# A change to a kernel

A Trainium2 kernel in raw Bass. Each change is traced through the code before it is run; then its result is given, and at the end why.

## The inputs

From the reference program:

~~~python
D_MODEL = 1024
BATCH = 1
SEQ = 256
DEPTH = 2
N_A_LAYERS = DEPTH // 2
N_B_LAYERS = DEPTH - N_A_LAYERS
N_DENSE_LAYERS = (DEPTH + 1) // 2
N_MOE_LAYERS = DEPTH // 2
A_HEADS = 8
A_HEAD_DIM = D_MODEL // A_HEADS
A_WIDTH = A_HEADS * A_HEAD_DIM
A_CHUNK = 32
B_HEADS = 16
B_KV_HEADS = 4
B_GROUP = B_HEADS // B_KV_HEADS
B_HEAD_DIM = D_MODEL // B_HEADS
CMP_BLOCK = 32
CMP_STRIDE = 16
CMP_HIDDEN = 256
SEL_BLOCK = 32
N_SELECT = 8
WINDOW = 512
Q_BLOCK = 64
N_BRANCH = 3
D_FF = 2816
N_EXPERTS = 8
TOP_K = 2
D_FF_EXPERT = 3584
NORM_EPS = 1e-6
SEL_BIG = 1e9
TINY = 1e-30
kernel_name = "yoco_hgrn2_nsa_moe_trunk"
_drawn_inputs = setup_inputs
def setup_inputs(seed: int = 0) -> dict:
    key = jax.random.key(seed)
    ks = jax.random.split(key, 25)
    dh = B_HEAD_DIM
    kv_cols = 6 * B_KV_HEADS * dh
    nsa_cols = B_HEADS * dh + N_BRANCH * B_HEADS
    return {
        "x": _normal(ks[0], (BATCH, SEQ, D_MODEL), 1.0),
        "norm_mix": 1.0 + _normal(ks[1], (DEPTH, D_MODEL), 0.02),
        "norm_ffn": 1.0 + _normal(ks[2], (DEPTH, D_MODEL), 0.02),
        "hgrn_w_in": _normal(ks[3], (N_A_LAYERS, D_MODEL, 4 * A_WIDTH), D_MODEL ** -0.5),
        "hgrn_w_out": _normal(ks[4], (N_A_LAYERS, A_WIDTH, D_MODEL), A_WIDTH ** -0.5),
        "hgrn_g_norm": 1.0 + _normal(ks[5], (N_A_LAYERS, A_HEAD_DIM), 0.02),
        "hgrn_lb_logits": _normal(ks[6], (N_A_LAYERS, A_WIDTH), 0.5),
        "kv_norm": 1.0 + _normal(ks[7], (D_MODEL,), 0.02),
        "kv_w": _normal(ks[8], (D_MODEL, kv_cols), D_MODEL ** -0.5),
        "cmp_pos_k": _normal(ks[9], (CMP_BLOCK, dh), 0.1),
        "cmp_w1_k": _normal(ks[10], (CMP_BLOCK * dh, CMP_HIDDEN), (CMP_BLOCK * dh) ** -0.5),
        "cmp_w2_k": _normal(ks[11], (CMP_HIDDEN, dh), CMP_HIDDEN ** -0.5),
        "cmp_pos_v": _normal(ks[12], (CMP_BLOCK, dh), 0.1),
        "cmp_w1_v": _normal(ks[13], (CMP_BLOCK * dh, CMP_HIDDEN), (CMP_BLOCK * dh) ** -0.5),
        "cmp_w2_v": _normal(ks[14], (CMP_HIDDEN, dh), CMP_HIDDEN ** -0.5),
        "k_norm": 1.0 + _normal(ks[15], (N_BRANCH, dh), 0.02),
        "nsa_w_in": _normal(ks[16], (N_B_LAYERS, D_MODEL, nsa_cols), D_MODEL ** -0.5),
        "nsa_w_out": _normal(ks[17], (N_B_LAYERS, B_HEADS * dh, D_MODEL), (B_HEADS * dh) ** -0.5),
        "nsa_q_norm": 1.0 + _normal(ks[18], (N_B_LAYERS, dh), 0.02),
        "ffn_w_gu": _normal(ks[19], (N_DENSE_LAYERS, D_MODEL, 2 * D_FF), D_MODEL ** -0.5),
        "ffn_w_down": _normal(ks[20], (N_DENSE_LAYERS, D_FF, D_MODEL), D_FF ** -0.5),
        "moe_router": _normal(ks[21], (N_MOE_LAYERS, D_MODEL, N_EXPERTS), D_MODEL ** -0.5),
        "moe_w_gu": _normal(ks[22], (N_MOE_LAYERS, N_EXPERTS, D_MODEL, 2 * D_FF_EXPERT), D_MODEL ** -0.5),
        "moe_w_down": _normal(ks[23], (N_MOE_LAYERS, N_EXPERTS, D_FF_EXPERT, D_MODEL), D_FF_EXPERT ** -0.5),
    }
def setup_inputs(seed=0):
    import zlib
    import numpy as np
    out = dict(_drawn_inputs(seed))
    spreads = {}
    factors = {'hgrn_g_norm': 3.165,
     'kv_norm': 5.166,
     'cmp_pos_k': 5.886,
     'k_norm': 4.073,
     'nsa_q_norm': 8.0,
     'cmp_pos_v': 7.895}
    for name, (base, spread) in spreads.items():
        noise = np.random.default_rng([zlib.crc32(name.encode()), seed]).standard_normal(out[name].shape)
        drawn = base * np.exp(spread * noise) if base else spread * noise
        out[name] = __import__('jax').numpy.asarray(drawn.astype(out[name].dtype))
    for name, factor in factors.items():
        out[name] = (out[name] * factor).astype(out[name].dtype)
    return out
~~~

## The kernel

This version passes the check below. Parts that the changes do not touch are left out, as marked.

~~~python
from contextlib import ExitStack
import concourse.bass as bass
import numpy as np
from concourse import mybir
F32 = mybir.dt.float32
F32R = mybir.dt.float32r
BF16 = mybir.dt.bfloat16
U8 = mybir.dt.uint8
I32 = mybir.dt.int32
ALU = mybir.AluOpType
ACT = mybir.ActivationFunctionType
AX = mybir.AxisListType
P = 128
T, D = 256, 1024
TB, KD = T // P, D // P
# ... lines 16 to 18 left out
FF, FFE, NE = 2816, 3584, 8
# ... lines 20 to 23 left out
ITEM = 4096
# ... lines 25 to 33 left out
HALF, RAWS, CHUNK = ITEM // 2, 22, 512
# ... lines 35 to 45 left out
DOWN_BANK = (6, 7, 2, 3)
GROUPS = (3, 2, 3, 3, 3, 2, 4, 2)
RANK = (0, 6, 2, 3, 4, 5, 1, 7)
LAST = NE - 1
BEFORE = tuple(sum(GROUPS[:p]) for p in range(NE + 1))
CAPS = tuple(32 * g for g in GROUPS)
BASE = tuple(32 * g for g in BEFORE[:NE])
MAIN = 32 * BEFORE[NE]
SPILL_G = 3
SPILL_Y = (6, 7, 0)
SPILL = T - min(CAPS)
SPILLS = NE * SPILL // (32 * SPILL_G)
ZEROS = (BASE[LAST], NE * SPILL)
WIDE = (384, 512)
COLS = (0, 4 * WIDE[0])
DEEP = (WIDE[0] // 32, WIDE[1] // 32)
# ... lines 62 to 68 stand in the diff
assert 4 * sum(WIDE) == FFE and SPILL % (32 * SPILL_G) == 0
C_ID, C_IOTA, C_TRI = 0, 128, 256
C_QPOS = 384
C_KPOS = C_QPOS + TB * NH * 2
C_CMASK = C_KPOS + TB * 2
C_CPOS = C_CMASK + TB * 32
C_TIE = C_CPOS + 2
C_HALF = C_TIE + 64
# ... lines 77 to 87 left out
def constants():
# ... lines 89 to 96 left out
    for tb in range(TB):
# ... lines 98 to 111 left out
    for q in range(NE):
        f[:, C_TBL + q] = BASE[q]
        f[:, C_TBL + NE + q] = CAPS[q]
        f[:, C_TBL + 3 * NE + q] = RANK[q]
        f[:, C_TBL + 2 * NE + q] = MAIN + SPILL * q - CAPS[q] - BASE[q]
# ... lines 117 to 132 left out
def trunk(nc, x, norm_mix, norm_ffn, hgrn_w_in, hgrn_w_out, hgrn_g_norm, kv_norm, kv_w,
# ... lines 134 to 136 left out
    with ExitStack() as ctx:
# ... lines 138 to 143 left out
        h = sb("h", [P, TB, D])
        at_xs = -(-nc.sbuf_base // 32) * 32
        xs = sb("xs", [P, TB, D])
# ... lines 147 to 157 left out
        bank = ctx.enter_context(nc.psum_tensor("bank", [P, 8, 512], F32))
        class Area:
            def __init__(self, at=0):
                self.at = at
            def __call__(self, *dims):
                n = int(np.prod(dims))
                v = arena[:, self.at:self.at + n]
                self.at += n
                assert self.at <= ARENA, self.at
                if len(dims) == 1:
                    return v
                names = "abcd"[:len(dims)]
                kw = {names[i]: dims[i] for i in range(1, len(dims))}
                return v.rearrange(f"p ({' '.join(names)}) -> p {' '.join(names)}", **kw)
        def over(name, shape, at):
            return nc.alloc_sbuf_tensor_at(name, shape, F32R, offset=at)
        def spill_part(r):
            return ring[:, 1 + r // 2, HALF * (r % 2):HALF * (r % 2) + HALF]
# ... lines 176 to 182 stand in the diff
                places.append((len(homes), 0, size))
                homes.append(arena[:, first:first + CHUNK * size])
                continue
            while end + size > LENGTHS[home]:
                home, end = (home + 1) % len(LENGTHS), 0
            places.append((home, end, end + size))
            end += size
        def ring_part(n):
            home, first, last = places[n]
            return homes[home][:, CHUNK * first:CHUNK * last]
        def part_before(n):
            home, first, last = places[n]
            there = [m for m in range(max(0, n - 40), n) if places[m][0] == home and places[m][1] < last and first < places[m][2]]
            return max(there + [n - RAWS]) if there or n >= RAWS else None
# ... lines 197 to 201 left out
        n_arena = [over(f"n_arena{n}", [P, QUART], at_arena + 4 * at) for n, at in enumerate((5632, 6656, 9600, 10624))]
# ... lines 203 to 206 left out
        A = Area()
# ... lines 208 to 210 left out
        a_v = A(TB, D)
        a_so = xT[:, 0:4, :].rearrange("p k t -> p (k t)").rearrange("p (g j t) -> p g j t", g=2, j=4)
        a_sg = ring[:, 5, 0:TB * D].rearrange("p (b n) -> p b n", b=TB)
# ... lines 214 to 216 left out
        A = Area(2 * N_GU * T)
        f_sl = A(4, 256)
        f_hm = A(2, TB, 256)
        A = Area()
# ... lines 221 to 226 left out
        b_cS = arena[:, A.at:A.at + 4 * P].rearrange("p (j t) -> p j t", j=4)
        b_cin = A(TB * D)[:, 0:CB * NG * NCMP].rearrange("p (j g c) -> p j g c", g=NG, c=NCMP)
        b_gate = A(TB, 48)
        U = A.at
# ... lines 231 to 242 left out
        A = Area(U + 2 * 8 * DA + 512)
# ... lines 244 to 246 left out
        A = Area()
# ... lines 248 to 253 left out
        m_P = A(TB, CAPS[0])
# ... lines 255 to 257 left out
        m_ov, m_in, m_good, m_last, m_mix, m_over, m_to = (A(2, TB) for _ in range(7))
        m_r7, m_w7 = A(TB), A(TB)
        m_PW = A(TB, 2, 4, 32)
        m_PT = A(2, T)
        m_x = A(4, 256)
        m_sl = A(4, 512)
        assert A.at <= 6144
        m_rT = arena[:, 6144:6144 + KD * T].rearrange("p (k t) -> p k t", k=KD)
        A = Area(8192)
        m_t = A(4, DEEP[0], 32), A(4, DEEP[1], 32)
        m_y = A(4, 256)
        A = Area(14848)
        m_h = A(2, 512)
        m_xt = xT[:].rearrange("p k t -> p (k t)").rearrange("p (w g b t) -> p w g b t", w=2, g=4, b=8)
        m_got = ((m_xt[:, 0, :, :, :].rearrange("p g b t -> p (g b t)"), m_x.rearrange("p g c -> p (g c)")),
                 (m_sl[:, 2:4, :].rearrange("p g c -> p (g c)"), m_t[1][:, 2:4, :, :].rearrange("p g b t -> p (g b t)")))
        assert sorted(SENT_FIRST) == list(range(RAWS)) and places[20][0] == 2 and places[21][0] == 3
        assert LAST % 2 and GROUPS[LAST] == 2 and DEEP[1] == 16
        flag = sb("flag", [P, 1], I32)
        m_idx = sb("m_idx", [P, 6 * TB], I32)
        m_exp = sb("m_exp", [P, NE], I32)
        b_zero = arena[:, U + 4096:U + 4096 + 512]
        x_rows = nc.dram_tensor("x_rows", [MAIN + NE * SPILL, D], F32, kind="Internal").ap()
        y_rows, z_rows = (nc.dram_tensor(name, [zero + 1, D], F32, kind="Internal").ap()
# ... lines 282 to 316 left out
        SIGNALS = {0: 1, 1: 2, 2: 3, 3: 4, 4: 5, 13: 6, 18: 0}
        part_full = [slot_full[SIGNALS[r]] if r in SIGNALS else sem(f"part_full{r}") for r in range(RAWS - 2)] + [x_in, gain_in]
        landed_before = [2 * len(range(SIGNALS[r], I_MOE, SLOTS)) if r in SIGNALS else 0 for r in range(RAWS - 2)] + [2, 6]
        w_free, spill_full = sem("w_free"), sem("spill_full")
        zero_made, rows_zero, idx_ready, x_put, x_full, pick_ps, rows_ready, xt_ready = (
            sem(n) for n in ("zero_made", "rows_zero", "idx_ready", "x_put", "x_full", "pick_ps", "rows_ready", "xt_ready"))
        e_ps, e_sl, e_h, e_t, y_ps, y_ready, y_out = (
            sem(n) for n in ("e_ps", "e_sl", "e_h", "e_t", "y_ps", "y_ready", "y_out"))
        y_got = [sem(f"y_got{tb}") for tb in range(TB)]
        PT_ready, sc_taken = (
            sem(n) for n in ("PT_ready", "sc_taken"))
# ... lines 328 to 330 left out
        S_SS, S_MS, S_RS = 0, 8, 16
# ... lines 332 to 349 left out
        def inverse(i, tb):
            at = S_SS + 3 * (2 * i + tb) + 2
            return small[:, at:at + 1]
# ... lines 353 to 358 left out
        def quarter_used(d):
            n, a = divmod(d, 4)
# ... lines 361 to 363 left out
        def quarter(d):
            s, a = (I_GU + d // 4) % SLOTS, slice(QUART * (d % 4), QUART * (d % 4) + QUART)
# ... lines 366 to 368 left out
        def n_quarter(s):
            i, a = n_item(s) % SLOTS, slice(QUART * (s % 4), QUART * (s % 4) + QUART)
# ... lines 371 to 385 left out
        def v_quarter(s):
            i, a = (4 + s // 4) % SLOTS, slice(QUART * (s % 4), QUART * (s % 4) + QUART)
            return ring[:, i, a], ring_lo[i][:, a], ring_lo[1 + s // 4][:, a]
        def o_quarter(s):
            i, a = 1 + s // 4, slice(QUART * (s % 4), QUART * (s % 4) + QUART)
            return ring[:, i, a], ring_lo[i][:, a], ring_lo[(6, 0)[s // 4]][:, a]
        def left(i):
# ... lines 393 to 405 left out
                return quarter_used(4 * (i - I_GU) + 3)
            if i < I_KV:
                return res_ps, 8
            if i < I_CMP:
                return q_ps, 4
            if i < I_Q:
                return hid_ps, 2
# ... lines 413 to 421 stand in the diff
        def bank_free(*turn):
            p, ph, g = turns[turns.index(turn) - 8]
            if ph == "P turned":
                return PT_ready, 1
# ... lines 426 to 444 stand in the diff
        def _(sp):
            sp.dma_start(h[:, 0, :], x[0, 0:P, :]).then_inc(x_in, 16)
            sp.dma_start(h[:, 1, :], x[0, P:T, :]).then_inc(x_in, 16)
            i = 0
            def load(parts):
                nonlocal i
                if i >= SLOTS:
                    sp.wait_ge(*left(i - SLOTS))
                for dst, src in parts:
                    sp.dma_start(dst, src).then_inc(slot_full[i % SLOTS], 16)
# ... lines 455 to 460 left out
            for part in (1, 0, 2, 3):
                for c in range(2):
                    load(columns(w, part * D + c * 512))
# ... lines 464 to 483 left out
            sp.wait_ge(zero_made, 1)
            for a in range(2):
                sp.dma_start(x_rows[0:MAIN, :].rearrange("(n p) c -> p n c", n=8)[:, :, 512 * a:512 * a + 512],
                             b_zero[0:MAIN // 8, :].unsqueeze(1).broadcast_to([MAIN // 8, 8, 512])).then_inc(rows_zero, 16)
            for rows, zero in zip((y_rows, z_rows), ZEROS):
                sp.dma_start(rows[zero:zero + 1, :].rearrange("p (a c) -> p a c", a=2),
# ... lines 490 to 493 left out
            def weights(dst, s, e):
                ph, n = phase_of(s)
                if ph < 4:
                    c, up = PHASES[ph]
                    c0 = up * FFE + COLS[c]
                    src = moe_w_gu[0, bass.ds(e, 1), :, c0:c0 + 4 * WIDE[c]].rearrange("o (p k) c -> p (o k) c", k=KD)
                    return sp.dma_start(dst[:, 0:4 * WIDE[c]], src[:, n, :])
                c = ph - 4
                src = moe_w_down[0, bass.ds(e, 1), COLS[c]:COLS[c] + P * DEEP[c], :].rearrange(
# ... lines 503 to 515 stand in the diff
                    sp.wait_ge(res_ps, 11)
                if n == 18:
                    sp.wait_ge(res_ps, 12)
                if n == 20:
# ... lines 520 to 526 stand in the diff
                sp.wait_ge(y_ps, BEFORE[NE])
                for i in range(SPILLS):
                    p = i * NE // SPILLS
                    e = sp.value_load(m_exp[0:1, p:p + 1], min_val=0, max_val=NE - 1)
                    for s in range(N_PART):
                        ph, n = phase_of(s)
                        if n == 0 and 1 <= ph <= 4:
                            sp.wait_ge(e_ps, E_ALL + 4 * SPILL_G * i + SPILL_G * ph)
                        if n == 0 and ph == 5:
                            sp.wait_ge(w_free, F_ALL + i + 1)
                        if n == 0 and ph == 0 and i:
                            sp.wait_ge(y_ps, BEFORE[NE] + SPILL_G * i)
                        weights(spill_part(n), s, e).then_inc(spill_full, 16)
                sp.wait_ge(h_ready, 13)
            for j in range(4):
                tb, half = divmod(j, 2)
                sp.wait_ge(sc_taken, j + 1)
                sp.dma_start(out[0, P * tb:P * tb + P, 512 * half:512 * half + 512],
                             h[:, tb, 512 * half:512 * half + 512]).then_inc(out_done, 16)
            sp.wait_ge(out_done, 64)
        @block.gpsimd
        def _(pool):
# ... lines 549 to 558 left out
            def norm(i):
                for tb in range(TB):
                    inverse_rms(S_SS + 3 * (2 * i + tb), 1, D, ss_ready, 2 * i + tb + 1, rs_ready)
# ... lines 562 to 590 left out
            def rows(block, r0, G, q):
                return block[r0, 256 * q:256 * q + 256].rearrange("(g t) c -> t g c", t=32)
            def bring(r0, G):
                for q in range(4):
                    pool.dma_start(m_x[32 * q:32 * q + 32, 0:G, :], rows(x_rows, r0, G, q)).then_inc(x_full, 16)
            def store(block, r0, G):
                for q in range(4):
                    pool.dma_start(rows(block, r0, G, q), m_y[32 * q:32 * q + 32, 0:G, :]).then_inc(y_out, 16)
# ... lines 599 to 604 left out
            def brought(first, block):
                for tb in range(TB):
                    for j in range(2):
                        n = first + TB * j + tb
                        pool.indirect_dma_start(m_got[tb][j], None, block,
                                                bass.IndirectOffsetOnAxis(m_idx[:, n:n + 1], 0)).then_inc(y_got[tb], 16)
            pool.wait_ge(rows_zero, 64)
            pool.wait_ge(idx_ready, 1)
            pool.wait_ge(xs_ready, 4)
# ... lines 614 to 622 stand in the diff
            pool.wait_ge(idx_ready, 2)
            brought(4, y_rows)
            pool.wait_ge(route_ready, 2)
            most = pool.value_load(flag[0:1, 0:1], min_val=0, max_val=T)
            with pool.If(most > 0):
                pool.wait_ge(sc_taken, 4)
                step(pool.memset(m_x, 0.0))
                pool.dma_start(x_rows[MAIN:, :].rearrange("(n p) c -> p n c", p=P),
                               m_x.rearrange("p g c -> p (g c)").unsqueeze(1).broadcast_to([P, NE * SPILL // P, D])
# ... lines 632 to 635 left out
                for i in range(SPILLS):
                    at = slice(MAIN + 32 * SPILL_G * i, MAIN + 32 * SPILL_G * (i + 1))
                    pool.wait_ge(xt_ready, i + LAST)
                    bring(at, SPILL_G)
                    pool.wait_ge(y_ready, i * SPILL_G + (S_ALL + SPILL_G))
                    store(z_rows, slice(at.start - MAIN, at.stop - MAIN), SPILL_G)
# ... lines 642 to 644 left out
        def _(act):
# ... lines 646 to 661 left out
            def transposed(g0, dst=xT):
                for b in (1, 3):
                    act.wait_ge(xT_ps, b + 1)
                    for k in (2 * b, 2 * b + 1):
                        last = act.activation(dst[:, k, :], bank[:, b, 256 * (k % 2):256 * (k % 2) + 256],
                                              ACT.Copy, scale=gain[:, g0 + k:g0 + k + 1])
# ... lines 668 to 672 left out
            def weight_high(*ss):
                for s in ss:
# ... lines 675 to 677 left out
                    act.activation(v_quarter(s)[2], v_quarter(s)[0], ACT.Copy).then_inc(v_hi, 1)
            act.wait_ge(xT_dve, 2)
            act.wait_ge(xT_act, 2)
            act.activation(f_xhi[:, :, :], xT[:, :, :], ACT.Copy).then_inc(v_hi, 1)
# ... lines 682 to 698 left out
            def out_high(s):
# ... lines 700 to 702 left out
                act.activation(o_quarter(s)[2], o_quarter(s)[0], ACT.Copy).then_inc(v_hi, 1)
# ... lines 704 to 706 left out
            for n in range(9):
                if n >= 1:
                    for grp in range(2):
                        m = LEVELS[n]
                        hs = slice(4 * grp, 4 * grp + 4)
# ... lines 712 to 723 left out
                if n < 8:
                    act.wait_ge(proj_ready, 9 + n)
                    it, tb = divmod(n % 4, 2)
                    dst = (a_v if n < 4 else a_sg)[:, tb, 512 * it:512 * it + 512]
                    act.activation(dst, bank[:, n % 4, :], ACT.Copy).then_inc(qv_taken, 1)
# ... lines 729 to 736 left out
            def o_turned(j):
                tb, grp = divmod(j, 2)
                act.wait_ge(oT_ps, j + 1)
                act.activation(o_xhi[:, 4 * grp:4 * grp + 4, P * tb:P * tb + P],
                               bank[:, 4 + j, :].rearrange("p (k t) -> p k t", k=4),
                               ACT.Copy, scale=gain[:, G_HG:G_HG + 1]).then_inc(oT_act, 1)
# ... lines 743 to 755 left out
            def round_to(n):
                for d in range(quarters[0], min(n, N_QUART)):
# ... lines 758 to 760 left out
                    act.activation(f_whi[d % F_PARTS][:, :], quarter(d)[0], ACT.Copy).then_inc(q_hi, 1)
# ... lines 762 to 773 left out
            for n in range(N_GU + 1):
# ... lines 775 to 783 left out
                if n:
                    act.wait_ge(hT_ps, n)
                    act.activation(f_hhi[:, 2 * n - 2:2 * n, :].rearrange("p b t -> p (b t)"), bank[:, 4 + (n - 1) % 2, :],
                                   ACT.Copy).then_inc(f_h_ok, 1)
# ... lines 788 to 795 left out
            def weight_high(*ss):
                for s in ss:
# ... lines 798 to 800 left out
                    act.activation(n_high(s), n_quarter(s)[0], ACT.Copy).then_inc(q_hi, 1)
# ... lines 802 to 809 left out
            def query_rows_high(half):
# ... lines 811 to 813 left out
                act.activation(q_xhi[:, 4 * half:4 * half + 4, :], xT[:, 4 * half:4 * half + 4, :],
                               ACT.Copy).then_inc(f_x_ok, 1)
# ... lines 816 to 827 left out
            for j in range(6):
                it, tb = divmod(j, 2)
                if j == 1:
                    weight_high(6, 7)
                if j == 2:
# ... lines 833 to 837 left out
                    act.dma_start(b_wg, nsa_w_in[0, :, D:D + 48].rearrange("(k p) c -> p k c", p=P)).then_inc(wr_in, 16)
# ... lines 839 to 844 left out
                if it == 0:
                    act.activation(b_raw[:, tb, 0:512].rearrange("p (g v d) -> p v g d", v=2, g=NG),
                                   bank[:, KV_BANK[j], :].rearrange("p (v g d) -> p v g d", v=2, g=NG),
                                   ACT.Copy, scale=inverse(2, tb)).then_inc(kv_raw, 1)
                else:
                    if j > 2:
                        act.wait_ge(kv_ss, j - 2)
                    step(act.activation(b_v[:, it - 1, tb, :], bank[:, KV_BANK[j], 256:512], ACT.Copy,
# ... lines 853 to 859 left out
            for kv in range(2):
                act.wait_ge(hid_ps, kv + 1)
                act.wait_ge(init_ok, 3)
                for o in (0, DH):
                    last = act.activation(b_hs[o:o + NG * NCMP, kv, :], bank[o:o + NG * NCMP, 4 + kv, 0:CH], ACT.Copy)
# ... lines 865 to 896 left out
            def turned_copied(u):
# ... lines 898 to 900 left out
                act.activation(b_pT[:, u % 2, 4:8, :], bank[:, 5, :].rearrange("p (n t) -> p n t", n=4),
                               ACT.Copy).then_inc(pT_act, 1)
            def heads_copied(tb, g):
                act.wait_ge(heads_ps, NG * tb + g + 1)
                act.activation(xT[:, 2 * g:2 * g + 2, P * tb:P * tb + P],
                               heads_bank(g).rearrange("p (k t) -> p k t", k=2), ACT.Copy).then_inc(heads_ok, 1)
# ... lines 907 to 928 left out
            def turned_gained(tb, b, k0, count):
                act.wait_ge(n3_ps, count)
                for k in range(k0, k0 + 4):
                    last = act.activation(m_rT[:, k, P * tb:P * tb + P], bank[:, b, P * (k - k0):P * (k - k0) + P],
                                          ACT.Copy, scale=gain[:, G_FFN1 + k:G_FFN1 + k + 1])
# ... lines 934 to 941 left out
            act.activation(m_wt[:, 1, :], m_wt[:, 1, :], ACT.Exp).then_inc(lg_exp, 1)
            act.activation(small[:, 506:507], cf[:, C_ONE:C_ONE + 1], ACT.Silu)
            def gated(g, b, c, made, taken):
                act.wait_ge(e_ps, made)
                act.wait_ge(e_h, taken)
                act.activation(m_sl[:, g, 0:WIDE[c]], bank[:, b, 0:WIDE[c]], ACT.Silu).then_inc(e_sl, 1)
            def result(g, b, made, sent):
# ... lines 949 to 965 stand in the diff
                act.wait_ge(pick_ps, 6)
                with act.Fori(0, SPILLS) as i:
                    act.activation(small[:, 506:507], cf[:, C_ONE:C_ONE + 1], ACT.Silu)
                    for c in range(2):
                        for g in range(SPILL_G):
                            gated(g, g, c, i * (4 * SPILL_G) + (E_ALL + 2 * c * SPILL_G + g + 1),
                                  i * (2 * SPILL_G) + (T_ALL + c * SPILL_G))
                    for g in range(SPILL_G):
                        result(g, SPILL_Y[g], i * SPILL_G + (BEFORE[NE] + g + 1), i * 64 + Y_SENT)
        @block.vector
        def _(dve):
# ... lines 977 to 1034 left out
            for n in range(1, 9):
                m = LEVELS[n]
                for grp in range(2):
                    hs = slice(4 * grp, 4 * grp + 4)
# ... lines 1039 to 1043 left out
                for grp in range(2):
                    take_pairs(n - 1, grp)
                    hs = slice(4 * grp, 4 * grp + 4)
# ... lines 1047 to 1061 left out
            def rows_low(j):
                tb, grp = divmod(j, 2)
                dve.wait_ge(oT_act, j + 1)
                ks, ts = slice(4 * grp, 4 * grp + 4), slice(P * tb, P * tb + P)
# ... lines 1066 to 1068 left out
            for j in range(4):
                tb, grp = divmod(j, 2)
# ... lines 1071 to 1100 left out
            def residual(first, j):
                tb, half = divmod(j, 2)
                dve.wait_ge(res_ps, first + j + 1)
                dst = h[:, tb, 512 * half:512 * half + 512]
                made = bank[:, DOWN_BANK[j] if first else j, :]
                dve.tensor_tensor(dst, dst, made, ALU.add).then_inc(h_ready, 1)
# ... lines 1107 to 1424 left out
            for tb in range(TB):
                last = dve.tensor_scalar(m_P[:, tb, :], cf[:, C_IOTA:C_IOTA + CAPS[0]], m_pos[:, tb, 0:1],
# ... lines 1427 to 1438 left out
            for g in range(GROUPS[0]):
                dve.wait_ge(pick_ps, g + 1)
# ... lines 1441 to 1464 left out
            dve.tensor_copy(m_exp[:, :], m_order).then_inc(route_ready, 1)
# ... lines 1466 to 1469 left out
            last_one = m_Q[:, :, LAST].unsqueeze(1).broadcast_to(pair)
# ... lines 1471 to 1492 left out
            step(dve.tensor_tensor(m_mix, m_wt, m_good, ALU.mult))
# ... lines 1494 to 1502 left out
            last.then_inc(sel_ready, 1)
            def mix(tb, j, weights):
                return dve.scalar_tensor_tensor(h[:, tb, :], m_got[tb][j], weights[:, j, tb:tb + 1], h[:, tb, :],
                                                ALU.mult, ALU.add)
            def turned_rows(w, G, came):
                dve.wait_ge(x_full, came)
                step(dve.transpose(m_xt[:, w, 0:G, :, :], m_x[:, 0:G, :].rearrange("p g (a b) -> p g b a", b=KD)))
# ... lines 1510 to 1516 stand in the diff
                    dve.wait_ge(e_t, turned)
                dve.tensor_tensor(m_h[:, w, 0:WIDE[c]], m_sl[:, g, 0:WIDE[c]], bank[:, b, 0:WIDE[c]],
# ... lines 1519 to 1542 stand in the diff
            for tb in range(TB):
                dve.wait_ge(pick_ps, tb + 5)
                for half in range(2):
                    dst = h[:, tb, 512 * half:512 * half + 512].rearrange("p (j c) -> p j c", j=2)
                    dve.tensor_tensor(dst, dst, bank[:, 4 * tb + 2 * half:4 * tb + 2 * half + 2, 0:256],
                                      ALU.add).then_inc(sc_taken, 1)
            dve.wait_ge(route_ready, 2)
            most = dve.value_load(flag[0:1, 0:1], min_val=0, max_val=T)
            with dve.If(most > 0):
                before = step.n
                with dve.Fori(0, SPILLS) as i:
                    step.n, step.loop = 0, i + before
                    dve.wait_ge(e_ps, i * (4 * SPILL_G) + E_ALL)
                    turned_rows(0, SPILL_G, i * 64 + (64 * NE))
# ... lines 1557 to 1563 stand in the diff
                step.n, step.loop = before + SPILLS, None
                for tb in range(TB):
                    dve.wait_ge(y_got[tb], 64)
                    for j in range(2):
                        step(mix(tb, j, m_over))
                dve.memset(small[:, 500:501], 0.0).then_inc(h_ready, 1)
        @block.tensor
        def _(pe):
            mm, tp = nc.tensor.matmul, nc.tensor.transpose
# ... lines 1573 to 1594 left out
            for j in range(8):
# ... lines 1596 to 1600 left out
                for hh in range(2):
                    c0 = (2 * (j % 2) + hh) * P
                    for k in range(KD):
                        if j == 0 and hh == 0 and k % 2 == 0:
                            pe.wait_ge(xT_act if k % 4 else xT_dve, k // 4 + 1)
                        last = mm(bank[:, j % 4, 256 * hh:256 * hh + 256], cols(i)[:, k, c0:c0 + P],
                                  xT[:, k, :], start=k == 0, stop=k == KD - 1)
                last.then_inc(proj_ready, 1)
            def pairs(n, grp):
# ... lines 1610 to 1616 left out
                for tb in range(TB):
                    for hh in range(4):
                        hd = 4 * grp + hh
                        b = 4 + 2 * grp + tb
                        if n == MLEV:
                            if tb == 0:
                                last = mm(bank[:, b, P * hh:P * hh + P], a_kl[:, hd, 0:P], a_ql[:, hd, P:T],
                                          start=True, stop=True)
                            continue
                        ts = slice(P * tb, P * tb + P)
                        last = mm(bank[:, b, P * hh:P * hh + P], (a_kl if m > 1 else a_k)[:, hd, ts],
                                  (a_ql if m else a_q)[:, hd, ts], start=True, stop=True)
                last.then_inc(pair_ps, 1)
            for n in range(9):
                if n < 8:
                    it, tb = divmod(n, 2)
                    pe.wait_ge(qv_taken, n + 1)
                    for a in range(2):
                        s = 4 * it + 2 * a
                        pe.wait_ge(v_hi, s + 3)
                        for kind in range(3):
# ... lines 1638 to 1642 left out
                            for k in range(4 * a, 4 * a + 4):
                                w = v_quarter(s + k % 4 // 2)[1 if kind == 1 else 2]
                                last = mm(bank[:, n % 4, :], x_[:, k, P * tb:P * tb + P],
# ... lines 1646 to 1651 left out
            def recurrent_out(j):
                tb, grp = divmod(j, 2)
                pe.wait_ge(pair_taken, 17 + grp)
                for hh in range(4):
                    cs = slice(512 * grp + P * hh, 512 * grp + P * hh + P)
                    dst = bank[:, j, P * hh:P * hh + P]
                    if tb:
                        mm(dst, a_so[:, grp, hh, :], a_v[:, 0, cs], start=True, stop=False)
                    last = mm(dst, a_st[:, grp, tb, hh, :], a_v[:, tb, cs], start=not tb, stop=True)
                last.then_inc(o_ps, 1)
            def out_hgrn(j, a, kinds):
                tb, c = divmod(j, 2)
# ... lines 1664 to 1666 left out
                for kind in kinds:
# ... lines 1668 to 1672 left out
                    for k in range(4 * a, 4 * a + 4):
                        w = o_quarter(s + k % 4 // 2)[1 if kind == 2 else 2]
                        last = mm(bank[:, j, :], x_[:, k, P * tb:P * tb + P], w[:, 512 * (k % 2):512 * (k % 2) + 512],
# ... lines 1676 to 1771 left out
            def turned(j):
# ... lines 1773 to 1936 left out
            def router(tb, k0, n):
                for k in range(k0, k0 + n):
                    last = mm(bank[:, 6, 8 * tb:8 * tb + 8], m_rT[:, k, P * tb:P * tb + P], m_wr[:, k, :],
# ... lines 1940 to 1942 left out
            def out_half(j, ks=range(KD)):
                tb, c = divmod(j, 2)
                arrived(I_OUT + c)
                for k in ks:
                    last = mm(bank[:, OUT_BANK[j], :], xT[:, k, P * tb:P * tb + P], cols(I_OUT + c)[:, k, :],
# ... lines 1948 to 1953 left out
            for kv in range(2):
                for half in range(2):
                    last = mm(bank[:, 2, DH * kv:DH * kv + DH], b_hid[:, kv, half, :], b_w2[:, kv, half, :],
# ... lines 1957 to 2059 left out
            mm(bank[:, 5, 0:24], tri, sel_b[:, :], start=True, stop=False)
            mm(bank[:, 5, 8:24], ones, sel_b[:, 0:NE].unsqueeze(1).broadcast_to([P, 2, NE]), start=False, stop=False)
            mm(bank[:, 5, 16:24], ones, sel_b[:, NE:2 * NE], start=False, stop=True).then_inc(rank_ps, 1)
            pe.wait_ge(xs_ready, 4)
            pe.wait_ge(sel_ready, 2)
            for g in range(GROUPS[0]):
                for tb in range(TB):
                    for q in range(4):
                        last = mm(bank[32 * q:32 * q + 32, 7 - g, 0:256], m_P[:, tb, 32 * g:32 * g + 32],
                                  xs[:, tb, 256 * q:256 * q + 256], start=tb == 0, stop=tb == 1)
                last.then_inc(pick_ps, 1)
            def block_product(b, g, k, w, c, x):
                for j in range(4):
# ... lines 2073 to 2081 stand in the diff
                r = n % RAWS
                pe.wait_ge(part_full[r], 16 * (landed_before[r] + n // RAWS + 1))
                return ring_part(n)
# ... lines 2085 to 2091 stand in the diff
                        if p == 0 and ph == 0 and k == 0:
                            pe.wait_ge(rows_ready, g + 1)
                        last = block_product(bank_of(p, ph, g), g, k, w, c, p % 2)
                        if k == KD - 1:
                            last.then_inc(e_ps, 1)
                    if k < KD - 1:
                        last.then_inc(w_free, 1)
# ... lines 2099 to 2121 stand in the diff
                        for tb in range(TB):
# ... lines 2123 to 2133 stand in the diff
                for g in range(2):
                    for j in range(4):
                        rows = slice(32 * j, 32 * j + 32)
                        last = mm(bank[:, 4 * tb + j, 0:256], m_PT[rows, g, P * tb:P * tb + P], m_y[rows, g, :],
                                  start=g == 0, stop=g == 1)
                last.then_inc(pick_ps, 1)
            pe.wait_ge(route_ready, 2)
            most = pe.value_load(flag[0:1, 0:1], min_val=0, max_val=T)
            with pe.If(most > 0):
                pe.wait_ge(sc_taken, 4)
                with pe.Fori(0, SPILLS) as i:
                    pe.wait_ge(xt_ready, i + (LAST + 1))
                    pe.wait_ge(y_ready, i * SPILL_G + S_ALL)
                    for ph, (c, up) in enumerate(PHASES):
                        pe.wait_ge(spill_full, i * (16 * N_PART) + 16 * FIRST[ph + 1])
                        if up:
                            pe.wait_ge(e_h, i * (2 * SPILL_G) + (T_ALL + c * SPILL_G))
                        else:
                            pe.wait_ge(e_sl, i * (2 * SPILL_G) + (T_ALL + c * SPILL_G))
                        for g in range(SPILL_G):
                            for k in range(KD):
                                last = block_product(SPILL_G * up + g, g, k, spill_part(k), c, 0)
                            last.then_inc(e_ps, 1)
                    pe.wait_ge(e_t, i * (2 * SPILL_G) + (T_ALL + 2 * SPILL_G))
                    for c in range(2):
                        pe.wait_ge(spill_full, i * (16 * N_PART) + 16 * (FIRST[5] if c == 0 else N_PART))
# ... lines 2160 to 2166 stand in the diff
                            last.then_inc(w_free, 1)
_INS = ["x", "norm_mix", "norm_ffn", "hgrn_w_in", "hgrn_w_out", "hgrn_g_norm", "kv_norm", "kv_w",
        "cmp_pos_k", "cmp_w1_k", "cmp_w2_k", "cmp_pos_v", "cmp_w1_v", "cmp_w2_v", "k_norm",
        "nsa_w_in", "nsa_w_out", "nsa_q_norm", "ffn_w_gu", "ffn_w_down", "moe_router", "moe_w_gu",
        "moe_w_down"]
def kernel(**inputs):
    import concourse.bacc as bacc
# ... lines 2174 to 2182 left out
    args.append(nc.dram_tensor("out_h", (1, T, D), F32, kind="ExternalOutput").ap())
    trunk(nc, *args)
    result = run_bass_kernel_spmd(nc, [arrays], core_ids=[0])
    return result.results[0]["out_h"]
~~~

## The check

Each version is built for the chip and then run in the instruction-level simulator with its race detector on. The run must end, and the outputs must be finite and agree with the reference within bounds. A version can fail by a data race, a semaphore race, a deadlock, NaN or inf, wrong values, a read of memory that it has not written, or a refusal by the build. The simulator fills memory that was never written with NaN and refuses most reads of bytes that still belong to an earlier tile.

## Change 1, to the kernel above

~~~diff
--- before.py
+++ after.py
@@ -62,7 +62,15 @@
 PHASES = ((0, 0), (0, 1), (1, 0), (1, 1))
 FIRST = (0, 8, 16, 24, 32, 38)
 N_PART = 46
-SIZES = tuple(4 * WIDE[0] // CHUNK if q < 16 else 4 for q in range(N_PART))
+NARROW, FULL, DOWN = 0, 1, 2
+PAIR = 5
+ORDER = (*((p, part) for p in range(PAIR) for part in range(3)),
+         (PAIR, NARROW), (PAIR + 1, NARROW), (PAIR, FULL), (PAIR, DOWN), (PAIR + 1, FULL), (PAIR + 1, DOWN),
+         *((p, part) for p in range(PAIR + 2, NE) for part in range(3)))
+STREAM = tuple((p, s) for p, part in ORDER for s in (range(0, 16), range(16, 32), range(32, N_PART))[part])
+TURN_ROWS = {(PAIR - 1, FULL): PAIR + 1, (PAIR, FULL): PAIR + 2,
+             **{(q - 1, NARROW): q for q in range(1, NE) if q not in (PAIR + 1, PAIR + 2)}}
+SIZES = tuple(4 * WIDE[0] // CHUNK if s < 16 else 4 for p, s in STREAM)
 LENGTHS = (SLOTS * ITEM // CHUNK - 8, 8, 4, 4)
 EARLY = {13: (8192, 3), 14: (14848, 3), 16: (9728, 4)}
 SENT_FIRST = (*range(13), 13, 14, 16, 21, 15, 17, 18, 19, 20)
@@ -176,7 +184,7 @@
         homes = [ring[:, 1:SLOTS, :].rearrange("p s n -> p (s n)"), ring[:, 0, :], arena[:, 6144:8192], arena[:, 12800:14848]]
         places, home, end = [], 0, 0
         for n in range(NE * N_PART):
-            size = SIZES[n % N_PART]
+            size = SIZES[n]
             if n in EARLY:
                 first, chunks = EARLY[n]
                 assert size == chunks
@@ -413,9 +421,17 @@
             if i < I_OUT:
                 return q_ps, i - I_Q + 3
             return res_ps, 8 + (i - I_OUT) + 3
+        def inners(p, c):
+            return sum(GROUPS[q] for q, part in ORDER[:ORDER.index((p, c))] if part != DOWN)
         def products(p, ph):
-            return 4 * BEFORE[p] + ph * GROUPS[p]
-        turns = [(p, ph, g) for p in range(NE) for ph in range(5) for g in range(GROUPS[p])]
+            return 2 * inners(p, ph // 2) + ph % 2 * GROUPS[p]
+        def inner(p, c, g):
+            if (p, c) == (PAIR, 0):
+                return m_t[1][:, 2 + g, 0:DEEP[0], :]
+            return m_t[c][:, g, :, :]
+        def inner_free(p, c):
+            return BEFORE[p - 1] if (p, c) == (PAIR + 1, 0) else BEFORE[p]
+        turns = [(p, ph, g) for p, part in ORDER for ph in ((0, 1), (2, 3), (4,))[part] for g in range(GROUPS[p])]
         turns.insert(turns.index((LAST, 1, 0)), (LAST, "P turned", 0))
         def bank_of(*turn):
             return turns.index(turn) % 8
@@ -426,19 +442,19 @@
             if ph == 4:
                 return y_ready, BEFORE[p] + g + 1
             c, up = PHASES[ph]
-            return (e_h if up else e_sl), 2 * BEFORE[p] + c * GROUPS[p] + g + 1
+            return (e_h if up else e_sl), inners(p, c) + g + 1
         def phase_of(s):
             ph = max(q for q in range(6) if FIRST[q] <= s)
             return ph, s - FIRST[ph]
         def ends_phase(s):
             return s + 1 in FIRST[1:5] or s + 1 == N_PART
         def part_used(n):
-            p, s = divmod(n, N_PART)
+            p, s = STREAM[n]
             if s + 1 == N_PART:
                 return y_ps, BEFORE[p + 1]
             if ends_phase(s):
-                return e_ps, products(p, phase_of(s)[0] + 1)
-            return w_free, (N_PART - 5) * p + sum(not ends_phase(q) for q in range(s + 1))
+                return e_ps, products(p, phase_of(s)[0]) + GROUPS[p]
+            return w_free, sum(not ends_phase(q) for _, q in STREAM[:n + 1])
         E_ALL, T_ALL, F_ALL, S_ALL = 4 * BEFORE[NE], 2 * BEFORE[NE], (N_PART - 5) * NE, BEFORE[NE]
         Y_SENT = 64 * LAST
         @block.sync
@@ -503,13 +519,13 @@
                     "o (p b) c -> p (o b) c", b=DEEP[c])
                 return sp.dma_start(dst.rearrange("p (b c) -> p b c", c=D), src[:, 2 * n:2 * n + 2, :])
             sp.wait_ge(q_ps, 4)
-            e = 0
+            expert = [0] * NE
             for n in (*SENT_FIRST, *range(len(SENT_FIRST), NE * N_PART)):
-                p, s = divmod(n, N_PART)
+                p, s = STREAM[n]
                 if s == 0 and p:
                     if p == 1:
                         sp.wait_ge(route_ready, 1)
-                    e = sp.value_load(m_exp[0:1, p:p + 1], min_val=0, max_val=NE - 1)
+                    expert[p] = sp.value_load(m_exp[0:1, p:p + 1], min_val=0, max_val=NE - 1)
                 if n == 13:
                     sp.wait_ge(heads_ok, 8)
                 if n == 15:
@@ -520,7 +536,7 @@
                     sp.wait_ge(lg_ps, 2)
                 if part_before(n) is not None:
                     sp.wait_ge(*part_used(part_before(n)))
-                weights(ring_part(n), s, e).then_inc(part_full[n % RAWS], 16)
+                weights(ring_part(n), s, expert[p]).then_inc(part_full[n % RAWS], 16)
             sp.wait_ge(route_ready, 2)
             most = sp.value_load(flag[0:1, 0:1], min_val=0, max_val=T)
             with sp.If(most > 0):
@@ -614,9 +630,10 @@
             put()
             pool.wait_ge(x_put, 64)
             for p in range(1, NE):
-                if p >= 2:
-                    pool.wait_ge(xt_ready, p - 1)
-                bring(slice(BASE[p], BASE[p] + CAPS[p]), GROUPS[p])
+                for q in ((), (p, p + 1) if p == PAIR else (p,))[p != PAIR + 1]:
+                    if q >= 2:
+                        pool.wait_ge(xt_ready, q - 1)
+                    bring(slice(BASE[q], BASE[q] + CAPS[q]), GROUPS[q])
                 pool.wait_ge(y_ready, BEFORE[p])
                 store(y_rows, slice(BASE[p - 1], BASE[p - 1] + CAPS[p - 1]), GROUPS[p - 1])
             pool.wait_ge(y_out, Y_SENT)
@@ -949,17 +966,16 @@
                 act.wait_ge(y_ps, made)
                 act.wait_ge(y_out, sent)
                 act.activation(m_y[:, g, :], bank[:, b, 0:256], ACT.Copy).then_inc(y_ready, 1)
-            for p in range(NE):
-                G = GROUPS[p]
-                for c in range(2):
-                    for g in range(G):
-                        n = products(p, 2 * c) + g
-                        gated(g, bank_of(p, 2 * c, g), c, n + 1, 2 * BEFORE[p] + c * G)
-                    if p == LAST and c == 0:
-                        act.wait_ge(pick_ps, 4)
-                        act.activation(m_PT.rearrange("p g t -> p (g t)"), bank[:, bank_of(LAST, "P turned", 0), :], ACT.Copy).then_inc(PT_ready, 1)
-                for g in range(G if p < LAST else 1):
-                    result(g, bank_of(p, 4, g), BEFORE[p] + g + 1, 64 * p)
+            for p, part in ORDER:
+                if part == DOWN:
+                    for g in range(GROUPS[p] if p < LAST else 1):
+                        result(g, bank_of(p, 4, g), BEFORE[p] + g + 1, 64 * p)
+                    continue
+                for g in range(GROUPS[p]):
+                    gated(g, bank_of(p, 2 * part, g), part, products(p, 2 * part) + g + 1, inners(p, part))
+                if (p, part) == (LAST, NARROW):
+                    act.wait_ge(pick_ps, 4)
+                    act.activation(m_PT.rearrange("p g t -> p (g t)"), bank[:, bank_of(LAST, "P turned", 0), :], ACT.Copy).then_inc(PT_ready, 1)
             act.wait_ge(route_ready, 2)
             most = act.value_load(flag[0:1, 0:1], min_val=0, max_val=T)
             with act.If(most > 0):
@@ -1510,7 +1526,7 @@
                 dve.tensor_tensor(m_xt[:, w, 0:G, :, :], m_xt[:, w, 0:G, :, :],
                                   gain[:, G_ROWS:G_ROWS + KD].unsqueeze(1).unsqueeze(3).broadcast_to([P, G, KD, 32]),
                                   ALU.mult).then_inc(xt_ready, 1)
-            def hidden(g, w, b, c, made, gate, turned, done):
+            def hidden(g, w, b, c, to, made, gate, turned, done):
                 dve.wait_ge(e_ps, made)
                 dve.wait_ge(e_sl, gate)
                 if turned is not None:
@@ -1519,24 +1535,25 @@
                                   ALU.mult).then_inc(e_h, 1)
                 dve.wait_ge(e_h, gate)
                 dve.wait_ge(y_ps, done)
-                dve.transpose(m_t[c][:, g, :, :],
+                dve.transpose(to,
                               m_h[:, w, 0:WIDE[c]].rearrange("p (a b) -> p b a", b=DEEP[c])).then_inc(e_t, 1)
-            for p in range(NE):
-                G = GROUPS[p]
-                for c in range(2):
-                    for g in range(G):
-                        n = products(p, 2 * c + 1) + g
-                        at = 2 * BEFORE[p] + c * G + g
-                        hidden(g, at % 2, bank_of(p, 2 * c + 1, g), c, n + 1, at + 1, at - 1 if at >= 2 else None,
-                               BEFORE[p])
-                    if c == 0 and p < LAST:
-                        dve.wait_ge(e_ps, 4 * BEFORE[p])
-                        turned_rows((p + 1) % 2, GROUPS[p + 1], 64 * (p + 1))
-                    if c == 0 and p == LAST:
-                        for tb in range(TB):
-                            dve.wait_ge(y_got[tb], 32)
-                            for j in range(2):
-                                step(mix(tb, j, m_mix))
+            for p, part in ORDER:
+                if part == DOWN:
+                    continue
+                for g in range(GROUPS[p]):
+                    at = inners(p, part) + g
+                    hidden(g, at % 2, bank_of(p, 2 * part + 1, g), part, inner(p, part, g), products(p, 2 * part + 1) + g + 1,
+                           at + 1, at - 1 if at >= 2 else None, inner_free(p, part))
+                if (p, part) in TURN_ROWS:
+                    q = TURN_ROWS[p, part]
+                    if q >= 2:
+                        dve.wait_ge(e_ps, products(q - 2, 3) + GROUPS[q - 2])
+                    turned_rows(q % 2, GROUPS[q], 64 * q)
+                if (p, part) == (LAST, NARROW):
+                    for tb in range(TB):
+                        dve.wait_ge(y_got[tb], 32)
+                        for j in range(2):
+                            step(mix(tb, j, m_mix))
             dve.wait_ge(y_ps, BEFORE[NE])
             dve.wait_ge(y_out, Y_SENT)
             dve.tensor_copy(m_y[:, 1, :], bank[:, bank_of(LAST, 4, 1), 0:256]).then_inc(y_ready, 1)
@@ -1557,7 +1574,7 @@
                     for c in range(2):
                         for g in range(SPILL_G):
                             at = T_ALL + c * SPILL_G + g
-                            hidden(g, at % 2, SPILL_G + g, c,
+                            hidden(g, at % 2, SPILL_G + g, c, m_t[c][:, g, :, :],
                                    i * (4 * SPILL_G) + (E_ALL + (2 * c + 1) * SPILL_G + g + 1),
                                    i * (2 * SPILL_G) + (at + 1), i * (2 * SPILL_G) + (at - 1),
                                    i * SPILL_G + BEFORE[NE])
@@ -2073,9 +2090,9 @@
                     last = mm(bank[32 * j:32 * j + 32, b, 0:WIDE[c]], m_xt[:, x, g, k, :],
                               w[:, WIDE[c] * j:WIDE[c] * j + WIDE[c]], start=k == 0, stop=k == KD - 1)
                 return last
-            def row_product(y, g, b, w, c):
+            def row_product(y, x, b, w, c):
                 for j in range(4):
-                    last = mm(bank[32 * j:32 * j + 32, y, 0:256], m_t[c][:, g, b, :], w[:, b % 2, 256 * j:256 * j + 256],
+                    last = mm(bank[32 * j:32 * j + 32, y, 0:256], x[:, b, :], w[:, b % 2, 256 * j:256 * j + 256],
                               start=c == 0 and b == 0, stop=c == 1 and b == DEEP[1] - 1)
                 return last
             def arrived_part(n):
@@ -2085,7 +2102,7 @@
             def wide(p, ph):
                 c, up = PHASES[ph]
                 for k in range(KD):
-                    w = arrived_part(N_PART * p + FIRST[ph] + k)
+                    w = arrived_part(STREAM.index((p, FIRST[ph] + k)))
                     for g in range(GROUPS[p]):
                         if k == 0 and turns.index((p, ph, g)) >= 8:
                             pe.wait_ge(*bank_free(p, ph, g))
@@ -2099,23 +2116,27 @@
             def down(p, c):
                 G, parts = GROUPS[p], DEEP[c] // 2
                 for i in range(parts):
-                    w = arrived_part(N_PART * p + FIRST[4 + c] + i).rearrange("p (b c) -> p b c", c=D)
+                    w = arrived_part(STREAM.index((p, FIRST[4 + c] + i))).rearrange("p (b c) -> p b c", c=D)
                     for b in (2 * i, 2 * i + 1):
                         for g in range(G):
                             if b == 0 and c == 0:
                                 pe.wait_ge(*bank_free(p, 4, g))
                             if b == 0:
-                                pe.wait_ge(e_t, 2 * BEFORE[p] + c * G + g + 1)
-                            last = row_product(bank_of(p, 4, g), g, b, w, c)
+                                pe.wait_ge(e_t, inners(p, c) + g + 1)
+                            last = row_product(bank_of(p, 4, g), inner(p, c, g), b, w, c)
                             if c and b == DEEP[1] - 1:
                                 last.then_inc(y_ps, 1)
                     if not (c and i == parts - 1):
                         last.then_inc(w_free, 1)
-            for p in range(NE):
-                if p:
+            for p, part in ORDER:
+                if part == DOWN:
+                    down(p, 0)
+                    down(p, 1)
+                    continue
+                if part == NARROW and p:
                     pe.wait_ge(xt_ready, p)
-                wide(p, 0)
-                if p == LAST:
+                wide(p, 2 * part)
+                if (p, part) == (LAST, NARROW):
                     pe.wait_ge(sel_ready, 3)
                     pe.wait_ge(*bank_free(LAST, "P turned", 0))
                     for g in range(2):
@@ -2123,11 +2144,7 @@
                             last = tp(bank[:, bank_of(LAST, "P turned", 0), T * g + P * tb:T * g + P * tb + P],
                                       m_PW[:, tb, g, :, :].rearrange("p j t -> p (j t)"), ident)
                     last.then_inc(pick_ps, 1)
-                wide(p, 1)
-                wide(p, 2)
-                wide(p, 3)
-                down(p, 0)
-                down(p, 1)
+                wide(p, 2 * part + 1)
             pe.wait_ge(e_h, T_ALL)
             pe.wait_ge(y_ready, S_ALL)
             for tb in range(TB):
@@ -2160,7 +2177,7 @@
                         for b in range(DEEP[c]):
                             w = spill_part(b // 2).rearrange("p (b c) -> p b c", c=D)
                             for g in range(SPILL_G):
-                                last = row_product(SPILL_Y[g], g, b, w, c)
+                                last = row_product(SPILL_Y[g], m_t[c][:, g, :, :], b, w, c)
                                 if c and b == DEEP[1] - 1:
                                     last.then_inc(y_ps, 1)
                         if c == 0:
~~~

### Trace

1. Hunks in order.
- Constants: new `PAIR`, `ORDER`, `STREAM`, `TURN_ROWS`; `SIZES` becomes one entry per streamed part.
- `places`: `SIZES[n]`.
- Helpers: `inners`, `products`, `inner`, `inner_free`, `turns`, `bank_free`, `part_used`; these set the thresholds on e_ps, e_sl, e_h, e_t, w_free, y_ps and the bank numbers.
- sync: `STREAM[n]` and an `expert` list.
- gpsimd: two `bring`s at p=5 and none at p=6 (m_x, x_full).
- scalar: `gated`, `result` and the m_PT copy follow `ORDER`.
- vector: `hidden` takes `to`; `turned_rows` follows `TURN_ROWS` (m_xt, m_t).
- tensor: `row_product` takes its operand; `wide`/`down` follow `ORDER`. Spill calls are adapted.

2. Numbers. `GROUPS` = 3,2,3,3,3,2,4,2 gives `BEFORE` = 0,3,5,8,11,14,16,20,22. The tail of `ORDER` is (5,N),(6,N),(5,F),(5,D),(6,F),(6,D),(7,N),(7,F),(7,D). `inners`: (4,1)=25, (5,0)=28, (6,0)=30, (5,1)=34, (6,1)=36, (7,0)=40, (7,1)=42, end 44 = T_ALL. `products`: (5,0)=56, (5,1)=58, (6,0)=60, (6,1)=64, (5,2)=68, (5,3)=70, (6,2)=72, (6,3)=76, (7,0)=80, end 88 = E_ALL. For p=0, `products(0,3)+3` is 6+3+3 = 12, the old value.

3. Does the weight stream match what the tensor queue consumes? `STREAM` takes parts 0–15, 16–31, 32–45 per `ORDER` entry; the tensor loop runs `wide(p, 2 * part)`, `wide(p, 2 * part + 1)` or both `down`s. The orders agree. A narrow part is 3 chunks = 1536 = 4*384 columns; others are 2048. Per expert, w_free rises 4*7+13 = 41 times, matching `not ends_phase`. `part_used` for a phase end gives `products + GROUPS[p]`, the count after its last k. Down's end gives `BEFORE[p+1]`, and the downs still run 0 to 7.

4. Can a ring region be refilled too soon, or two loads share one part_full count? `max(there + [n - RAWS])` names a part no older than n-22, and consumption is in stream order, so all earlier overlaps are consumed too. The next load on that semaphore follows consumption of n-22. Each load waits only for an earlier part, so no cycle arises. Parts 0–45 keep their p=0 placement, so `EARLY` and the asserted homes stand.

5. Which expert is loaded? Position 6 has s == 0 before position 5 reaches s=16; a single `e` would then be wrong, but `weights(ring_part(n), s, expert[p])` uses the list. Route_ready is waited on at p=1, first in order. Two loaded values are live here; how the builder allots registers is not printed, so nothing is rested on that.

6. Hidden buffers. `inner(5,0,g)` is `m_t[1][:, 2 + g, 0:12, :]`, 12 by 32, the same shape as an m_t[0] group. Old readers: down(4), whose third group used index 2; the wait is y_ps >= BEFORE[5] = 14, after down(4). (6,0) overwrites m_t[0], last read by down(4,0); `inner_free` returns BEFORE[5] = 14, enough because expert 5 did not use m_t[0]. (5,1) writes groups 0,1 of m_t[1], also at 14. (6,1) writes all four groups at y_ps >= 16, after down(5) has read both sets. (7,0) waits for 20. The reader `down(5,0)` waits e_t >= 29, 30 and takes `inner(p, c, g)`, so it reads written bytes only.

7. m_h and m_sl. `at` runs 28,29 | 30–33 | 34,35 | 36–39 without gaps, so `at % 2` and e_t >= at-1 protect m_h. `gated` waits e_h >= `inners(p, part)`: every earlier m_sl group has been multiplied. The signal order on scalar and vector follows `ORDER`, so the counts name the right groups.

8. m_xt. Turn 5 follows (4,0) in slot 1, waiting e_ps >= products(3,3)+3 = 44. Turn 6 follows (4,1) in slot 0, waiting 50+3+3 = 56: expert 4's products are finished. Turn 7 follows (5,1) in slot 1, waiting 72: expert 5 is finished, while expert 6 reads slot 0. Turns 1–4 keep their old places. For q=1 no wait is issued, where the old threshold was 0.

9. m_x. The index expression gives (p,) ordinarily, (5,6) at 5 and () at 6. Each bring q >= 2 waits xt_ready q-1, so the prior rows have been transposed; x_full reaches 64*q only by bring q, so no other increment meets that wait.

10. Is there a cycle through the double bring or the late turn 7? Bring 6 waits xt_ready 5, made after hidden(4,0), which needs y_ps 11 only. Store 4 then follows. Turn 7 stops the vector queue until bring 7, which stands behind `y_ready` 16, hence behind result(5) and down(5). Down(5) needs e_t 36 at most, made before turn 7. Its banks need e_h from (6,0), also before. Result(5) needs y_out 320, through store 4, issued at p=5. Scalar has result(5) before gated(6,F). The chain drains.

11. PSUM turns, counted from (5,0,0)=0: (5,1) 2–3, (6,0) 4–7, (6,1) 8–11, (5,2) 12–13, (5,3) 14–15, (5,4) 16–17, (6,2) 18–21, (6,3) 22–25, (6,4) 26–29, (7,0) 30–31, P turned 32, (7,1) 33–34, (7,2) 35–36, (7,3) 37–38, (7,4) 39–40. Turn 4 needs -4, an up bank of expert 4; turns 5–7 need y_ready 12–14. Turn 8 needs turn 0's e_sl 29. Turns 24,25 need y_ready 15,16, issued before gated(6,F). Turn 40 needs turn 32, through `PT_ready`. Each predecessor's reader completes without later tensor work. The Trainium skill's PSUM page makes simultaneous access to one bank and quadrant an error; eight-turn reuse behind the reader's semaphore keeps the engines apart.

12. The late gather overlays m_x, m_sl[2:4], m_xt slot 0 and m_t[1][2:4]. It is issued after y_out 448, hence after result(6) and down(6). Hidden(6,1), which fed that down, follows turn 7 on the vector queue, and inside `turned_rows` `step` holds the gain multiply behind the transpose. Expert 7 uses groups 0,1 and slot 1. No overlap is left.

13. Spill calls: `hidden` receives nine arguments in the new order, and `row_product` receives `m_t[c][:, g, :, :]`, what it formerly indexed. E_ALL = 88, T_ALL = 44 and the 41*8 w_free total are unchanged.

14. Weighing: no fault found. The riskiest access is the narrow hidden of expert 5 kept in m_t[1][2:4] until down(5); it is closed by y_ps >= 14 before the write and >= 16 before the overwrite by (6,1). The turn-7 stall costs time only. The forecast is a pass, with builder register limits as the residual doubt.

Verdict before the run: it passes the check (chance of passing: 89 in 100).

### Result

The version passed the check. It also gave the right result on a Trainium2 chip.

## Why change 1 passed

A near version deadlocked:

~~~text
DeadlockException: Deadlock detected!
simulate(): machine quiescent with 37 timeline(s) still parked — deadlock:
  Core 0: PE waits for SP, SP waits for PE.
  The program has branches, so an instruction said to be still to come may never run.
  Core 0: PE is stuck at I-16344 (Matmult, kernel.py:2090): slot_full6 (Sem106) is 352 and must be >= 368. SP I-1703 (DMACopy, kernel.py:516) would add 16, but comes 1 instruction after I-18954, where SP is stuck; 4 more instructions would add to it.
  Core 0: SP is stuck at I-18954 (FusedRegOps, just before kernel.py:516): e_ps (Sem238) is 70
~~~

From that version to this one:

~~~diff
--- before.py
+++ after.py
@@ -454,5 +454,5 @@
                 return y_ps, BEFORE[p + 1]
             if ends_phase(s):
-                return e_ps, products(p, phase_of(s)[0] + 1)
+                return e_ps, products(p, phase_of(s)[0]) + GROUPS[p]
             return w_free, sum(not ends_phase(q) for _, q in STREAM[:n + 1])
         E_ALL, T_ALL, F_ALL, S_ALL = 4 * BEFORE[NE], 2 * BEFORE[NE], (N_PART - 5) * NE, BEFORE[NE]
~~~

The easiest break is the release count of a weight part. The next phase in program order is no longer always the next phase of the same expert. After `(PAIR, NARROW)` comes `(PAIR + 1, NARROW)`, so `products(p, ph + 1)` can name a count reached much later. The line that holds is `return e_ps, products(p, phase_of(s)[0]) + GROUPS[p]`: the count at the end of that same phase.

Position 6, phase 1 shows the difference. Its end is 64 + 4 = 68. The near version asked for `products(6, 2)` = 72, which is the end of position 5's phase 3.

The message fits. PE waits for slot_full6 at 368. `SIGNALS` gives 6 to r = 13, and part 277 = 12*22 + 13 is the last part of phase 3 of position 5 (parts 270 to 277). e_ps stands at 70, the end of that expert's phase 2. SP is one instruction short of that load. The message does not print SP's threshold. By the code it must be 72, from part 261, the last of position 6's phase 1, since no other phase end before 277 asks for more than 70. Loading 277 would then need e_ps 72, which PE reaches only by consuming 277. With 68 the wait is already met.

The rule comes from the code and the message.

The trace in hindsight. Every step checks; none false. Steps 3 and 4 decided it: step 3 read `products + GROUPS[p]` as the count after a phase's last k, and step 4 saw that each load waits only for an earlier part. Step 3 gave no numbers for the pair, though step 2's 64 for (6,1) plus four groups gives the 68 that matters. Step 10's chain recounts: y_out 320, e_t 36, y_ready 16.

The pass settles, for this run, step 5's open doubt about two live loaded expert values. Step 12 leans on `step`, whose body is not printed.

To carry over. When phases of two experts are interleaved in an in-order stream, recompute the release threshold of each part that ends a phase as the count at the end of that same phase, and check that no load waits on a count that needs that load.
